# A change to a kernel

A Trainium2 kernel in raw Bass. Each change is traced through the code before it is run; then its result is given, and at the end why.

## The inputs

From the reference program:

~~~python
D_MODEL = 2048
BATCH = 1
SEQ = 256
DEPTH = 2
CHUNK = 64
EPS = 1e-6
N_BRANCH = 3
BRANCH_WIDTH = D_MODEL // 2
S5_WIDTH = BRANCH_WIDTH
S5_GROUP = 16
S5_GROUPS = S5_WIDTH // S5_GROUP
S5_STATE = 64
S5_BLOCK = 128
SSD_INNER = BRANCH_WIDTH
SSD_HEAD_DIM = 64
SSD_HEADS = SSD_INNER // SSD_HEAD_DIM
SSD_GROUPS = 2
SSD_STATE = 128
SSD_CONV = 4
SSD_CONV_DIM = SSD_INNER + 2 * SSD_GROUPS * SSD_STATE
ATT_HEAD_DIM = 64
ATT_HEADS = BRANCH_WIDTH // ATT_HEAD_DIM
ATT_KV_HEADS = 4
ATT_REP = ATT_HEADS // ATT_KV_HEADS
ATT_WIDTH = ATT_HEADS * ATT_HEAD_DIM
ATT_KV_WIDTH = ATT_KV_HEADS * ATT_HEAD_DIM
WINDOW = 128
WINDOW_CHUNKS = WINDOW // CHUNK
ROT_DIM = ATT_HEAD_DIM // 4
ROPE_THETA = 500000.0
IN_SIZES = (S5_WIDTH, S5_WIDTH, SSD_INNER, SSD_CONV_DIM, SSD_HEADS,
            ATT_WIDTH, ATT_KV_WIDTH, ATT_KV_WIDTH, ATT_WIDTH, N_BRANCH * D_MODEL)
D_IN = sum(IN_SIZES)
kernel_name = "hybrid_s5_ssd_swa_gated_trunk"
~~~

The reference program's inputs, by name, type and shape:

~~~text
x: float32 [1, 256, 2048]
norm_w: float32 [2, 2048]
w_in: float32 [2, 2048, 13328]
s5_a_re: float32 [2, 64, 64]
s5_a_im: float32 [2, 64, 64]
s5_b_re: float32 [2, 64, 64, 16]
s5_b_im: float32 [2, 64, 64, 16]
s5_c_re: float32 [2, 64, 16, 64]
s5_c_im: float32 [2, 64, 16, 64]
s5_d: float32 [2, 1024]
s5_log_dt: float32 [2, 64]
s5_w_glu: float32 [2, 1024, 1024]
s5_b_glu: float32 [2, 1024]
ssd_conv_w: float32 [2, 4, 1536]
ssd_conv_b: float32 [2, 1536]
ssd_dt_bias: float32 [2, 16]
ssd_a_log: float32 [2, 16]
ssd_d: float32 [2, 16]
ssd_norm_w: float32 [2, 1024]
att_q_norm: float32 [2, 64]
att_k_norm: float32 [2, 64]
att_sinks: float32 [2, 16]
w_branch: float32 [2, 3, 1024, 2048]
w_out: float32 [2, 2048, 2048]
~~~

## The kernel

This version passes the check below. Parts that the changes do not touch are left out, as marked.

~~~python
import math
from contextlib import ExitStack
import numpy as np
import concourse.bass as bass
from concourse import mybir
F32 = mybir.dt.float32
F32R = mybir.dt.float32r
ALU = mybir.AluOpType
ACT = mybir.ActivationFunctionType
AX = mybir.AxisListType
P = 128
D_MODEL, TOK, DEPTH = 2048, 256, 2
KT = D_MODEL // P
BW = D_MODEL // 2
BT = BW // P
# ... lines 16 to 19 left out
EPS = 1e-6
PAIR = 2048
RAW, SPLIT = 2, 2
N_BC, N_KV, N_U, N_IN, N_GATE = 0, 4, 8, 16, 48
N_SG, N_GLU, N_BR, N_OUT, N_LAYER = 96, 104, 108, 132, 148
# ... lines 25 to 29 left out
for _n, _w in (("a_re", ST), ("a_im", ST), ("log_dt", ST), ("s5_d", BT), ("b_glu", BT), ("conv", 12 * 5),
               ("ssd_norm", BT), ("ssd_d", BT), ("q_norm", 1), ("k_norm", 1), ("dt_bias", 16), ("a_log", 16),
               ("sinks", 16), ("w_dt", KT * 16), ("c_re", ST * 16), ("c_im", ST * 16)):
# ... lines 33 to 37 left out
for _n, _w in (("tri", TOK), ("strict", P), ("ident", P), ("ones", P), ("blk", P), ("rot", P), ("amask", 384),
# ... lines 39 to 49 left out
def constants():
# ... lines 51 to 55 left out
    put("tri", np.concatenate([(k[:, None] <= k[None, :]), np.ones((P, P))], 1))
    put("strict", k[:, None] > k[None, :])
    put("ident", np.eye(P))
    put("ones", np.ones((P, P)))
# ... lines 60 to 76 left out
    cos, sin = np.ones((P, TOK)), np.zeros((P, TOK))
# ... lines 78 to 86 left out
    put("eps", np.full((P, 1), EPS))
    return c
class Steps:
    def __init__(self, sem, names):
        self.sem, self.names, self.seen = sem, names, []
    def mark(self, ins, name):
        self.seen.append(name)
        ins.then_inc(self.sem, 1)
        return ins
# ... lines 96 to 100 left out
def program(nc, x, norm_w, params, consts, bdense, stream, xs_out, order):
    with ExitStack() as ctx:
        def sem(name):
            return ctx.enter_context(nc.semaphore(name))
# ... lines 105 to 115 left out
        raw = sb("raw", [P, RAW, PAIR])
        w_hi = sb("w_hi", [P, SPLIT, PAIR], F32R)
        w_lo = sb("w_lo", [P, SPLIT, PAIR], F32R)
        h_hi = sb("h_hi", [P, KT, TOK], F32R)
        h_lo = sb("h_lo", [P, KT, TOK], F32R)
# ... lines 121 to 125 left out
        nw = sb("nw", [P, DEPTH + 1, KT])
        kt = sb("kt", [P, 2, TOK])
        vt = sb("vt", [P, 2, TOK])
        rstd = sb("rstd", [P, TOK])
        ssum = sb("ssum", [P, TOK])
# ... lines 131 to 135 left out
        bgh = sb("bgh", [P, BT])
# ... lines 137 to 184 left out
        wdt_hi = al("wdt_hi", [P, KT, 16], F32R)
        wdt_lo = al("wdt_lo", [P, KT, 16], F32R)
# ... lines 187 to 189 left out
        sv = al("sv", [P, 2, TOK])
        w0[0] = work
        x_old = al("x_old", [P, KT, TOK])
        w0[0] = work
        g2_hi = al("g2_hi", [P, BT, TOK], F32R)
        g2_lo = al("g2_lo", [P, BT, TOK], F32R)
# ... lines 196 to 203 left out
        mm = ctx.enter_context(nc.psum_tensor("mm", [P, 2, 512], F32))
        bs = ctx.enter_context(nc.psum_tensor("bs", [P, 512], F32))
        by = ctx.enter_context(nc.psum_tensor("by", [P, 512], F32))
        b4 = ctx.enter_context(nc.psum_tensor("b4", [P, 512], F32))
        b5 = ctx.enter_context(nc.psum_tensor("b5", [P, 512], F32))
        b6 = ctx.enter_context(nc.psum_tensor("b6", [P, 512], F32))
# ... lines 210 to 213 left out
        gscr = nc.dram_tensor("gscr", [3 * KT, P, TOK], F32)
        kscr = nc.dram_tensor("kscr", [2, P, TOK], F32)
        landed = [sem(f"landed{i}") for i in range(RAW)]
        hi_done = sem("hi_done")
        lo_done = sem("lo_done")
        pair_done = sem("pair_done")
        spilled = [sem(f"spilled{i}") for i in range(4)]
        const_in = sem("const_in")
        x_in = [sem(f"x_in{q}") for q in range(4)]
        nw_in = sem("nw_in")
# ... lines 224 to 234 left out
        x_sum = sem("x_sum")
# ... lines 236 to 244 left out
                s = Steps(sem({"P": "pe", "V": "vec", "A": "act", "G": "pool"}[e] + {"L": "_layer", "M": "_mix", "S": "_s5"}[kind]),
                          None if order is None else order[kind + e])
                steps[kind + e] = s
        LP, LV, LA, LG = (steps["L" + e] for e in "PVAG")
        MP, MV, MA, MG = (steps["M" + e] for e in "PVAG")
        SP, SV, SA, SGp = (steps["S" + e] for e in "PVAG")
        def C(name, w=None):
            a, n = CC[name]
            return cst[:, a:a + (w or n)]
# ... lines 254 to 256 left out
        class Where:
            def __init__(self, e):
                self.e, self.b = e, {}
            def layer(self, L):
                for s in (LP, LV, LA, LG):
                    self.b[s] = self.e.snap((L + 2) * s.n)
            def tile(self, L, I, c):
                for s in (MP, MV, MA, MG):
                    self.b[s] = self.e.snap((L * 8 + I * 2 + (c + 2)) * s.n)
            def s5(self, L, I, more):
                for s in (SP, SV, SA, SGp):
                    self.b[s] = self.e.snap((L * 8 + I + (more + 2)) * s.n)
            def last_tile(self, L):
                for s in (MP, MV, MA, MG, SP, SV, SA, SGp):
                    self.b[s] = self.e.snap((L * 8 + 9) * s.n)
            def wait(self, s, name, back=0):
                self.e.wait_ge(s.sem, self.b[s] + (s.place(name) - back * s.n))
            def settle(self):
                self.e.sem_inc(passed, 1)
# ... lines 276 to 287 stand in the diff
            def load(nb, j):
                e.wait_ge(lo_done, nb + (j + 1 + RAW))
                e.dma_start(raw[:, j % RAW, :], stream[nb + (j + RAW)]).then_inc(landed[j % RAW], 16)
            with e.Fori(0, DEPTH) as L:
                with e.Fori(0, N_GATE // 2 + 1) as I:
                    nb = e.snap(L * N_LAYER + I * 2)
                    for j in range(2):
                        load(nb, j)
                with e.Fori(0, 4) as I:
                    nb = e.snap(L * N_LAYER + N_GATE + I * 12)
                    g0 = e.snap(I * 12)
                    for c in range(2):
                        W.b[MA] = e.snap((L * 8 + I * 2 + (c + 2)) * MA.n)
# ... lines 301 to 321 left out
            e.wait_ge(x_out, (DEPTH + 1) * 64)
            e.wait_ge(x_copied, 16)
        @block.gpsimd
        def _(e):
# ... lines 326 to 329 left out
            e.sem_inc(x_sum, 1)
            def sum_squares(first, tile, known):
                e.wait_ge(x_sq, first)
                e.wait_ge(x_sum, first)
                W.settle()
                e.tensor_tensor(ssum[:], ssum[:], tile, ALU.add).then_inc(x_sum, 1)
            e.memset(nw[:, DEPTH, :], 1.0).then_inc(nw_pad, 1)
            e.memset(ssum[:], 0.0).then_inc(x_sum, 1)
            for m in range(KT):
                e.wait_ge(x_sq, m + 1)
                e.wait_ge(x_sum, m + 2)
                e.tensor_tensor(ssum[:], ssum[:], proj[:, 16 + m, :], ALU.add).then_inc(x_sum, 1)
            def s5_tile(L, I, more, between):
# ... lines 343 to 348 left out
                def turns(j):
# ... lines 350 to 357 left out
                    SGp.mark(e.tensor_scalar(tA[:], C("iota"), cur5[:, j:1 + j], ROUND, ALU.mult, ALU.add), f"ta{j}")
                    SGp.mark(e.tensor_scalar(tB[:], C("iota"), cur5[:, 4 + j:5 + j], 0.0, ALU.mult, ALU.add), f"tb{j}")
# ... lines 360 to 366 left out
                    SGp.mark(e.tensor_scalar(tA[:], C("iota"), cur5[:, 8 + j:9 + j], 0.0, ALU.mult, ALU.add), f"te{j}")
# ... lines 368 to 377 left out
                for r in range(2):
                    SGp.mark(e.tensor_tensor(bz[:, r], bd[:, r * 64:r * 64 + 64].unsqueeze(1).broadcast_to([P, 8, 64]),
                                             C("bmask").unsqueeze(2).broadcast_to([P, 8, 64]), ALU.mult), f"bz{r}")
                W.wait(SP, "C3", 1)
                for g in range(2):
                    rows = slice(64 * g, 64 * g + 64)
                    for r, nm in enumerate(("c_re", "c_im")):
# ... lines 385 to 397 left out
            with e.Fori(0, DEPTH) as L:
                W.layer(L)
                lw = e.snap(L * N_LAYER + RAW + 2)
                e.wait_ge(lo_done, lw)
# ... lines 402 to 404 left out
                W.wait(LA, "prep_end")
                W.wait(LP, "k_rot")
# ... lines 407 to 460 left out
                e.wait_ge(x_sum, e.snap(L * 17 + 18))
                W.wait(LP, "ss")
                W.settle()
                e.memset(ssum[:], 0.0).then_inc(x_sum, 1)
                with e.Fori(0, 4) as I:
                    for j in range(4):
                        e.wait_ge(x_sq, e.snap(L * 16 + I * 4 + (17 + j)))
                        e.wait_ge(x_sum, e.snap(L * 17 + I * 4 + (19 + j)))
                        W.settle()
                        e.tensor_tensor(ssum[:], ssum[:], proj[:, bass.ds(I * 4 + (16 + j), 1), :].rearrange("p a b -> p (a b)"),
                                        ALU.add).then_inc(x_sum, 1)
        @block.scalar
        def _(e):
            W = Where(e)
            for s in (LA, MA, SA):
# ... lines 476 to 479 left out
            def hi(nb, j):
                if isinstance(nb, int):
                    e.wait_ge(landed[j % RAW], 16 * (j // RAW + 1))
                    e.wait_ge(pair_done, nb + (j + 1))
                else:
                    e.wait_ge(landed[j % RAW], nb[1] + 16 * (j // RAW))
                    e.wait_ge(pair_done, nb[0] + (j + 1))
                e.activation(w_hi[:, j % SPLIT, :], raw[:, j % RAW, :], ACT.Copy).then_inc(hi_done, 1)
            def start(L, off, I=None, g=0):
                if I is None:
                    return e.snap(L * N_LAYER + off), e.snap((L * (N_LAYER // RAW) + (off // RAW + 1)) * 16)
                return e.snap(L * N_LAYER + I * g + off), e.snap((L * (N_LAYER // RAW) + I * (g // RAW) + (off // RAW + 1)) * 16)
            def inv_sqrt(S_, name, out, logs, v, wait):
                wait()
                S_.mark(e.activation(logs, v, ACT.Ln), name + "_ln")
                W.wait(S_, name + "_ln")
                S_.mark(e.activation(out, logs, ACT.Exp, scale=-0.5), name + "_r")
            for m in range(KT):
# ... lines 498 to 516 stand in the diff
                        LA.mark(e.activation(wdt_hi[:], PR("w_dt", 0, KT * 16).rearrange("p (k c) -> p k c", k=KT), ACT.Copy), "wdt_hi")
                        LA.mark(e.activation(bgh[:], PR("b_glu", 0, BT), ACT.Copy, scale=0.5), "bgh")
                        W.wait(LV, "s5_ax")
                        LA.mark(e.activation(sp[:, 2, :], sp[:, 1, :], ACT.Tanh, scale=0.5), "s5_tanh")
                    if n == 1:
                        W.wait(LV, "turn_abs")
                        LA.mark(e.activation(sp[:, 5, :], sp[:, 3, :], ACT.Sin, scale=TWO_PI / 2), "s5_sin")
                        LA.mark(e.activation(sp[:, 6, :], sp[:, 4, :], ACT.Sin, scale=-TWO_PI / 2, bias=C("half_pi")), "s5_cos")
                    if n == 5:
                        W.wait(LV, "dt_abs")
                        LA.mark(e.activation(sd[:, 2, :], sd[:, 1, :], ACT.Exp, scale=-1.0), "dt_exp")
                    if n == 6:
                        W.wait(LV, "k_raw")
                        LA.mark(e.activation(kk[:, 0, :], kt[:].rearrange("p a b -> p (a b)"), ACT.Square), "k_sq")
                    if 4 <= n < 8:
# ... lines 532 to 535 left out
                        LA.mark(e.activation(bt[:], kk[:, 2, 0:TOK] if t % 2 == 0 else kk[:, 2, TOK:], ACT.Tanh, scale=0.5), f"bc_tanh{t}")
                    if n == 8:
                        inv_sqrt(LA, "k", kk[:, 0, :], kk[:, 1, :], kk[:, 3, :], lambda: W.wait(LV, "k_v"))
                    if n == 13:
                        W.wait(LV, "k_fin")
                        e.dma_start(kscr.rearrange("a p t -> p a t"), kt[:]).then_inc(k_out, 16)
                        LA.mark(e.activation(small[:, 12:13], C("half_pi"), ACT.Copy), "prep_end")
                def sines(j):
# ... lines 544 to 549 left out
                    SA.mark(e.activation(tab[:, j % 2, 0, :], zabs[:], ACT.Sin, scale=-TWO_PI, bias=C("half_pi")), f"cos{j}")
# ... lines 551 to 556 left out
                with e.Fori(0, 4) as I:
                    nb = start(L, N_IN, I, 8)
                    W.s5(L, I, 0)
                    for s in range(8):
                        hi(nb, s + 2)
# ... lines 562 to 571 left out
                with e.Fori(0, 4) as I:
                    nb = start(L, N_GATE, I, 12)
                    W.s5(L, I, 4)
                    for c in range(2):
# ... lines 576 to 578 left out
                        def sum_decays(h):
                            W.wait(MG, "cur1")
                            W.wait(MP, "diff0" if h else "diff1", 0 if h else 1)
                            for q, (nm, b) in enumerate((("strict", 0), ("ones", 1), ("strict", 1))):
                                MA.mark(e.activation(m1[:, q, :], C(nm), ACT.Copy, scale=cc[:, 16 + 2 * b + h:17 + 2 * b + h]),
# ... lines 584 to 605 left out
                        for t in range(6):
# ... lines 607 to 611 left out
                            hi(nb, s + 2)
# ... lines 613 to 617 left out
                            if t == 1:
                                inv_sqrt(MA, "q", qh[:], rq[:], rv[:], lambda: W.wait(MV, "q_v"))
# ... lines 620 to 658 left out
                def sg_tanh(j):
# ... lines 660 to 662 left out
                    LA.mark(e.activation(tsg[:, j % 2], proj[:, SG + 2 * j:SG + 2 * j + 2, :], ACT.Tanh, scale=0.5), f"sg_t{j}")
                def ssd_hi(q):
                    W.wait(LV, f"ssd_w{q}")
                    LA.mark(e.activation(ys[:, XS + 2 * q:XS + 2 * q + 2, :], proj[:, Z + 2 * q:Z + 2 * q + 2, :], ACT.Copy), f"ssd_hi{q}")
                def glu_hi(j):
                    W.wait(LV, f"glu_y{j}")
                    LA.mark(e.activation(ys[:, SG + 2 * j:SG + 2 * j + 2, :], proj[:, 2 * j:2 * j + 2, :], ACT.Copy), f"glu_hi{j}")
                for n in range(12):
                    hi(nb, n + 2)
                    if n == 1:
                        LA.mark(e.activation(g2_hi[:], proj[:, 0:BT, :], ACT.Copy), "g2_hi")
                    if 1 <= n < 5:
                        q = n - 1
                        if q >= 2:
                            W.wait(LP, f"ssd_ss{q - 2}")
                        LA.mark(e.activation(ssq[:, q % 2, :], proj[:, Z + 2 * q:Z + 2 * q + 2, :].rearrange("p a b -> p (a b)"),
                                             ACT.Square), f"ssd_sq{q}")
                    if n == 5:
                        inv_sqrt(LA, "ssd", acc[:, 0, :], nrm[:, 1, :], nrm[:, 0, :], lambda: W.wait(LV, "ssd_v"))
# ... lines 682 to 685 left out
                    if n >= 8:
# ... lines 687 to 690 left out
                        for a in range(2):
                            m = 2 * j + a
                            LA.mark(e.activation(tg[:, j % 2, a, :], mm[:, n % 2, a * 256:a * 256 + 256], ACT.Tanh, scale=0.25,
# ... lines 694 to 703 left out
                with e.Fori(0, 2) as I:
                    nb = start(L, N_BR, I, 12)
                    for j in range(12):
                        hi(nb, j + 2)
                        for a in range(2):
                            u = 2 * j + a
                            if u % 3 == 2:
# ... lines 711 to 713 left out
                                e.activation(h_hi[:, bass.ds(I * 8 + m, 1), :], acc[:, m % 2, :], ACT.Copy).then_inc(merged_hi, 1)
                with e.Fori(0, 4) as I:
                    nb = start(L, N_OUT, I, 4)
                    for j in range(4):
                        hi(nb, j + 2)
# ... lines 719 to 723 left out
        def _(e):
# ... lines 725 to 727 left out
            e.sem_inc(lo_done, RAW)
            e.sem_inc(summed, 5)
            def lo(nb, j):
                e.wait_ge(hi_done, nb + (j + 1))
                e.tensor_tensor(w_lo[:, j % SPLIT, :], raw[:, j % RAW, :], w_hi[:, j % SPLIT, :].bitcast(F32),
                                ALU.subtract).then_inc(lo_done, 1)
# ... lines 734 to 737 left out
            def newton(S, nm, y, t, v):
                W.wait(S_A[S], nm + "_r")
                S.mark(tt_(t, y, y, ALU.mult), nm + "_n1")
                W.wait(S, nm + "_n1")
                S.mark(tt_(t, t, v, ALU.mult), nm + "_n2")
                W.wait(S, nm + "_n2")
                S.mark(e.tensor_scalar(t, t, -0.5, 1.5, ALU.mult, ALU.add), nm + "_n3")
                W.wait(S, nm + "_n3")
                S.mark(tt_(y, y, t, ALU.mult), nm + "_n4")
                W.wait(S, nm + "_n4")
            S_A = {LV: LA, MV: MA}
            e.wait_ge(nw_in, 16)
            for m in range(KT):
# ... lines 751 to 757 stand in the diff
                e.wait_ge(x_w, e.snap((L + 1) * 16))
                for q in range(4):
# ... lines 760 to 769 stand in the diff
                    count[0] += 1
                    LV.mark(ins, name)
                    W.wait(LV, name)
                def S(k):
                    return sp[:, k, :]
                a_re, a_im = PR("a_re", 0, ST), PR("a_im", 0, ST)
                def s5_angles():
                    e.wait_ge(par_in, e.snap((L + 1) * 16))
                    W.wait(LA, "s5_dt")
                    chain(tt_(S(1), a_re, S(0), ALU.mult), "s5_ax")
                    chain(tt_(S(3), a_im, S(0), ALU.mult))
                    chain(e.tensor_scalar(S(4), S(3), INV_2PI, ROUND, ALU.mult, ALU.add))
                    chain(e.tensor_scalar(S(4), S(4), ROUND, None, ALU.subtract))
# ... lines 783 to 791 left out
                def s5_gamma():
                    W.wait(LA, "s5_tanh")
# ... lines 794 to 797 left out
                    W.wait(LA, "s5_cos")
# ... lines 799 to 833 left out
                def dt_softplus():
                    W.wait(LA, "dt_exp")
# ... lines 836 to 851 left out
                        W.wait(S_, nm + f"{sft - 1}")
                        S_.mark(e.scalar_tensor_tensor(dst[:, sft:TOK], src[:, 0:TOK - sft], wcol(3 - sft), dst[:, sft:TOK],
                                                       ALU.mult, ALU.add), nm + f"{sft}")
                def bc_dst(t):
                    return kk[:, 2, 0:TOK] if t % 2 == 0 else kk[:, 2, TOK:]
                ktf = flat(kt[:])
                def twice(a):
                    return a.unsqueeze(1).broadcast_to([P, 2, TOK])
                def two(a):
                    return a.rearrange("p (a b) -> p a b", a=2)
                nb = e.snap(L * N_LAYER)
                for n in range(16):
                    if n == 8:
# ... lines 865 to 870 stand in the diff
                    elif n < 6:
                        LV.mark(tt_(kt[:, n - 4, :], bank, rstd[:], ALU.mult), "k_raw" if n == 5 else "in4")
                    elif n < 8:
                        for t in range(2):
                            ins = e.tensor_scalar(vt[:, t, (n - 6) * 128:(n - 5) * 128], mm[:, n % 2, t * 128:t * 128 + 128],
                                                  rtok[:, t:t + 1], None, ALU.mult)
                        LV.mark(ins, f"in{n}")
                    else:
                        LV.mark(tt_(proj[:, U + n - 8, :], bank, rstd[:], ALU.mult), f"in{n}")
# ... lines 880 to 891 stand in the diff
                    if n == 2:
                        s5_gamma()
                    if n in (3, 4):
                        c_gamma(n - 3)
                    if n == 5:
                        W.wait(LP, "dt")
                        for t in range(2):
                            LV.mark(tt_(sd[:, 0, t * 16:t * 16 + 16], b6[:, 256 + t * 16:272 + t * 16], PR("dt_bias", 0, 16), ALU.add),
                                    f"dt_x{t}")
                        W.wait(LV, "dt_x1")
                        chain(e.scalar_tensor_tensor(D(1), D(0), -1.0, D(0), ALU.mult, ALU.max), "dt_abs")
                    if 5 <= n < 9:
                        t = n - 5
                        W.wait(LA, f"bc_tanh{t}")
# ... lines 906 to 912 left out
                    if n == 8:
                        W.wait(LP, "k_ss")
                        LV.mark(e.tensor_scalar(kk[:, 3, :], b7[:], 1.0 / HD, EPS, ALU.mult, ALU.add), "k_v")
                    if n == 9:
                        newton(LV, "k", kk[:, 0, :], kk[:, 1, :], kk[:, 3, :])
                        chain(e.scalar_tensor_tensor(kk[:, 1, :], ktf, PR("k_norm"), kk[:, 0, :], ALU.mult, ALU.mult), "kn")
                    if n == 10:
                        for g in range(2):
                            W.wait(LP, f"G{g}")
                            b = (b4, b5)[g]
                            tri = C("tri", P)
# ... lines 924 to 926 left out
                    if n == 12:
                        LV.mark(tt_(two(kk[:, 0, :]), two(kk[:, 1, :]), twice(C("cos")), ALU.mult), "k_c")
                        W.wait(LP, "k_rot")
                        chain(tt_(two(kk[:, 3, :]), two(b6[:]), twice(C("sin")), ALU.mult))
                        chain(tt_(ktf, kk[:, 0, :], kk[:, 3, :], ALU.add), "k_fin")
                        chain(e.tensor_scalar(small[:, 9:10], C("half_pi"), 0.0, None, ALU.mult), "prep_end")
                W.wait(LV, "in15")
                W.settle()
                def s5_halves(I, more):
                    bu = b4[:].rearrange("p (a b) -> p a b", a=2)
                    p2 = prod2[:]
                    def back(j):
# ... lines 939 to 941 left out
                        W.wait(SP, f"C{j - 2}" if j >= 2 else f"C{j + 2}", 0 if j >= 2 else 1)
# ... lines 943 to 981 left out
                with e.Fori(0, 4) as I:
# ... lines 983 to 985 left out
                    for s in range(8):
                        e.wait_ge(pair_done, nb + (s + 3))
                        tt_(flat(proj[:, bass.ds(I * 8 + (16 + s), 1), :]), mm[:, s % 2, 0:256], rstd[:], ALU.mult)
# ... lines 989 to 1003 left out
                        lo(nb, s + 2)
# ... lines 1005 to 1027 left out
                e.wait_ge(lo_done, e.snap(L * N_LAYER + N_GATE + 2 + RAW))
                W.settle()
                with e.Fori(0, 4) as I:
# ... lines 1031 to 1034 left out
                    for c in range(2):
# ... lines 1036 to 1044 left out
                        def att_scores(h):
                            W.wait(MP, f"A1_{h}")
                            W.wait(MA, "pes0" if h else "pes1", 0 if h else 1)
                            MV.mark(e.scalar_tensor_tensor(sc[:], b7[:, 0:384], HD ** -0.5, C("amask"), ALU.mult, ALU.add), f"sc{h}")
# ... lines 1049 to 1060 left out
                        for t in range(6):
# ... lines 1062 to 1064 left out
                            MV.mark(tt_(gt[:, s % 4, :], mm[:, s % 2, 0:256], rstd[:], ALU.mult), f"gt{t}")
# ... lines 1066 to 1069 left out
                            if t == 1:
                                W.wait(MP, "q_ss")
                                MV.mark(e.tensor_scalar(rv[:], b7[:, 0:256], 1.0 / HD, EPS, ALU.mult, ALU.add), "q_v")
# ... lines 1073 to 1098 left out
                            lo(nb, s + 2)
# ... lines 1100 to 1102 left out
                            if t == 2:
                                W.wait(MV, "qn")
                                MV.mark(tt_(qh[:], qn[:], C("cos"), ALU.mult), "q_c")
                                st_make(0)
                                W.wait(MP, "q_rot")
                                MV.mark(tt_(rq[:], b7[:, 256:512], C("sin"), ALU.mult), "q_s")
# ... lines 1109 to 1150 left out
                            if t == 1:
                                newton(MV, "q", qh[:], rq[:], rv[:])
# ... lines 1153 to 1162 left out
                def ssd_lo(q):
                    W.wait(LA, f"ssd_hi{q}")
                    LV.mark(tt_(ys[:, Z + 2 * q:Z + 2 * q + 2, :], proj[:, Z + 2 * q:Z + 2 * q + 2, :],
                                ys[:, XS + 2 * q:XS + 2 * q + 2, :].bitcast(F32), ALU.subtract), f"ssd_lo{q}")
                def glu_lo(j):
                    W.wait(LA, f"glu_hi{j}")
                    LV.mark(tt_(ys[:, 2 * j:2 * j + 2, :], proj[:, 2 * j:2 * j + 2, :],
                                ys[:, SG + 2 * j:SG + 2 * j + 2, :].bitcast(F32), ALU.subtract), f"glu_lo{j}")
                for n in range(12):
                    if n < 8:
                        e.wait_ge(pair_done, nb + (n + 3))
                        LV.mark(tt_(proj[:, SG + n, :], mm[:, n % 2, 0:256], rstd[:], ALU.mult), "sg_out" if n == 7 else f"sg{n}")
                    else:
# ... lines 1176 to 1179 left out
                        pairs = slice(SG + 2 * j, SG + 2 * j + 2)
                        W.wait(LA, f"sg_t{j}")
                        LV.mark(e.scalar_tensor_tensor(proj[:, pairs, :], tsg[:, j % 2], 1.0, proj[:, pairs, :], ALU.add, ALU.mult), f"sg_b{j}")
                        W.wait(LA, f"glu_t{2 * j + 1}")
                    lo(nb, n + 2)
                    if n == 2:
                        W.wait(LA, "g2_hi")
                        LV.mark(tt_(g2_lo[:], proj[:, 0:BT, :], g2_hi[:].bitcast(F32), ALU.subtract), "g2_lo")
                    if n == 5:
# ... lines 1189 to 1191 left out
                        W.wait(LP, "ssd_ss3")
                        LV.mark(e.tensor_scalar(nrm[:, 0, :], b4[:, 0:256], 1.0 / BW, EPS, ALU.mult, ALU.add), "ssd_v")
                    if n == 6:
                        newton(LV, "ssd", acc[:, 0, :], nrm[:, 1, :], nrm[:, 0, :])
# ... lines 1196 to 1212 left out
                with e.Fori(0, 2) as I:
# ... lines 1214 to 1217 left out
                    for j in range(12):
                        e.wait_ge(pair_done, nb + (j + 3))
                        e.wait_ge(gate_in[j % 2], gb + 16 * (j // 2))
                        for a in range(2):
# ... lines 1222 to 1229 left out
                            ins = e.scalar_tensor_tensor(dst, gin[:, j % 2, a, :], 1.0, mm[:, j % 2, a * 256:a * 256 + 256], ALU.add, ALU.mult)
                            ins.then_inc(summed, 1)
                            if b:
                                e.wait_ge(summed, sb_ + (k + 2 * b + 5))
                                ins = tt_(acc[:, m % 2, :], acc[:, m % 2, :], tmp[:], ALU.add)
                                ins.then_inc(summed, 1)
# ... lines 1236 to 1238 left out
                        lo(nb, j + 2)
                        for a in range(2):
                            u = 2 * j + a
                            m, b = u // 3, u % 3
                            if b == 2:
                                e.wait_ge(merged_hi, mb + (m + 3))
                                tt_(flat(h_lo[:, bass.ds(I * 8 + m, 1), :]), acc[:, m % 2, :],
                                    flat(h_hi[:, bass.ds(I * 8 + m, 1), :]).bitcast(F32), ALU.subtract).then_inc(merged_lo, 1)
                W.settle()
                e.wait_ge(nw_pad, 1)
                with e.Fori(0, 4) as I:
                    nb = e.snap(L * N_LAYER + N_OUT + I * 4)
                    e.wait_ge(x_back, e.snap((L + 1) * 16))
                    for j in range(4):
                        e.wait_ge(pair_done, nb + (j + 3))
                        x_tile = flat(proj[:, bass.ds(I * 4 + j, 1), :])
                        tt_(x_tile, mm[:, j % 2, 0:256], flat(x_old[:, bass.ds(I * 4 + j, 1), :]), ALU.add).then_inc(x_new, 1)
                        e.wait_ge(x_new, e.snap(L * 16 + I * 4 + (j + 1)))
                        W.settle()
                        e.tensor_scalar(flat(proj[:, bass.ds(I * 4 + j + 32, 1), :]), x_tile,
                                        flat(nw[:, bass.ds(L + 1, 1), bass.ds(I * 4 + j, 1)]), None, ALU.mult).then_inc(x_w, 1)
                        lo(nb, j + 2)
        @block.tensor
        def _(e):
            W = Where(e)
            for s in (LP, MP, SP):
                e.sem_inc(s.sem, 2 * s.n)
            e.sem_inc(pair_done, SPLIT)
            def prod3(out, whi, wlo, xhi, xlo, start, stop):
                e.matmul(out, whi, xlo, start=start, stop=False)
                e.matmul(out, wlo, xhi, start=False, stop=False)
                return e.matmul(out, whi, xhi, start=False, stop=stop)
            def pair(nb, j, before=None):
                e.wait_ge(lo_done, nb + (j + 1 + RAW))
                for k in range(KT):
                    if before and k % 4 == 0:
                        before(k // 4)
                    w = slice(k * P, k * P + P)
                    ins = prod3(mm[:, j % 2, 0:256], w_hi[:, j % 2, w], w_lo[:, j % 2, w], h_hi[:, k, :], h_lo[:, k, :],
                                k == 0, k == KT - 1)
                ins.then_inc(pair_done, 1)
            def units(nb, j, sides, before=None):
                e.wait_ge(lo_done, nb + (j + 1 + RAW))
                for a in (1, 0) if before else (0, 1):
                    if before and a == 0:
                        before()
                    xhi, xlo = sides[a]
                    for k in range(BT):
                        w = slice((a * BT + k) * P, (a * BT + k + 1) * P)
# ... lines 1288 to 1304 stand in the diff
                            for k in range(KT):
                                w, tok = slice(k * P, k * P + P), slice(t * P, t * P + P)
                                ins = prod3(mm[:, n % 2, tok], h_hi[:, k, tok], h_lo[:, k, tok], w_hi[:, n % 2, w], w_lo[:, n % 2, w],
                                            k == 0, k == KT - 1)
                        ins.then_inc(pair_done, 1)
# ... lines 1310 to 1315 stand in the diff
                        LP.mark(ins, "rtok")
                    if n == 3:
                        W.wait(LV, "wdt_lo")
                        for k in range(KT):
                            ins = prod3(b6[0:16, 0:256], wdt_hi[:, k, :], wdt_lo[:, k, :], h_hi[:, k, :], h_lo[:, k, :],
                                        k == 0, k == KT - 1)
                        LP.mark(ins, "dt_t")
                    if n == 5:
                        W.wait(LV, "dt_s")
                        W.settle()
                        for t in range(2):
                            ins = e.matmul(b6[:, 256 + t * 16:272 + t * 16], sv[0:16, 0, t * P:t * P + P], C("ident")[0:16, 0:16],
                                           start=True, stop=True)
                        LP.mark(ins, "dt")
                    if n == 7:
                        W.wait(LA, "k_sq")
                        LP.mark(e.matmul(b7[:], C("blk"), kk[:, 0, :], start=True, stop=True), "k_ss")
                    if n == 9:
                        W.wait(LV, "bc_silu3")
                        for g in range(2):
                            b = (b4, b5)[g]
                            e.matmul(b[:, 0:256], proj[:, BC + g, 0:P], proj[:, BC + 2 + g, :], start=True, stop=True)
                            LP.mark(e.matmul(b[:, 256:384], proj[:, BC + g, P:TOK], proj[:, BC + 2 + g, P:TOK], start=True, stop=True), f"G{g}")
                    if n == 11:
                        W.wait(LV, "kn")
                        LP.mark(e.matmul(b6[:], C("rot"), kk[:, 1, :], start=True, stop=True), "k_rot")
                def s5_products(I, more):
                    def bu(j):
                        W.wait(SGp, "bz1")
                        W.wait(SV, f"p2_{j - 1}" if j else "p2_3", 0 if j else 1)
                        for r in range(2):
                            ins = e.matmul(b4[:, r * 256:r * 256 + 256],
                                           bz[:, r, 2 * j:2 * j + 2, :].rearrange("p a b -> p (a b)"),
                                           proj[:, bass.ds(I + (U + more), 1), :].rearrange("p a b -> p (a b)"), start=True, stop=True)
                        SP.mark(ins, f"bu{j}")
                    def cs(j):
# ... lines 1352 to 1355 left out
                        for r in range(2):
                            ins = e.matmul(ps_s5[32 * j:32 * j + 32, :], cz[:, j, r, :], prod[:, j % 2, r, :],
                                           start=r == 0, stop=r == 1)
                        SP.mark(ins, f"C{j}")
# ... lines 1360 to 1383 left out
                with e.Fori(0, 4) as I:
# ... lines 1385 to 1388 left out
                    for c in range(2):
                        W.tile(L, I, c)
                        i = I * 2 + c
                        def diff(h):
# ... lines 1393 to 1396 left out
                            e.matmul(b6[:, 0:256], m1[:, 0, :], C("tri"), start=True, stop=False)
                            e.matmul(b6[:, 128:256], m1[:, 1, :], C("tri", P), start=False, stop=True)
                            MP.mark(e.matmul(b6[:, 256:384], m1[:, 2, :], C("tri", P), start=True, stop=True), f"diff{h}")
                        def ssd_y(h):
# ... lines 1401 to 1403 left out
                            rows = slice(64 * h, 64 * h + 64)
                            e.matmul(ps_ssd[rows, :], xdt[:, 0, h, :], stt_[:, 0:256], start=True, stop=False)
                            MP.mark(e.matmul(ps_ssd[rows, 128:256], xdt[:, 1, h, :], stt_[:, 256:384], start=False, stop=True), f"ys{h}")
                        def a1(h):
# ... lines 1408 to 1413 left out
                            rows = slice(64 * h, 64 * h + 64)
                            e.matmul(b7[:, 0:128], qh[rows, 0:P], kcur[rows, 0:P], start=True, stop=True)
                            MP.mark(e.matmul(b7[:, 128:384], qh[rows, P:TOK], kcur[rows, :], start=True, stop=True), f"A1_{h}")
                        def a2(h):
                            W.wait(MA, f"pn1{h}")
                            W.wait(MA, f"pt{h ^ 1}", 0 if h else 1)
                            for q in range(3):
                                ins = e.transpose(b5[:, q * P:q * P + P], pr[:, q * P:q * P + P], C("ident"))
                            MP.mark(ins, f"A2_{h}")
                        def a3(h):
                            W.wait(MA, f"pt{h}")
                            W.wait(MV, "yv")
                            rows = slice(64 * h, 64 * h + 64)
                            e.matmul(ps_att[rows, :], vcur[:, 0, :], pt[:, h, 0:256], start=True, stop=False)
                            MP.mark(e.matmul(ps_att[rows, 128:256], vcur[:, 1, :], pt[:, h, 256:384], start=False, stop=True), f"A3_{h}")
                        def halfway(t):
                            def stage(q):
                                if q == 2 and t == 1:
# ... lines 1432 to 1434 left out
                                    MP.mark(e.matmul(b7[:, 0:256], C("blk"), tq[:], start=True, stop=True), "q_ss")
                                if q == 2 and t == 4:
                                    a1(1)
                                if q == 2 and t == 3:
                                    W.wait(MV, "qn")
                                    MP.mark(e.matmul(b7[:, 256:512], C("rot"), qn[:], start=True, stop=True), "q_rot")
# ... lines 1441 to 1443 left out
                        for t in range(6):
                            s = 6 * c + t
                            pair(nb, s, halfway(t))
                            if t == 1:
                                W.wait(MV, "xc")
                                W.wait(MA, "ex1", 1)
                                for a in range(2):
                                    ins = e.transpose(b6[:, a * P:a * P + P], xc[:, a * P:a * P + P], C("ident"))
                                MP.mark(ins, "xT")
# ... lines 1453 to 1481 left out
                for n in range(12):
# ... lines 1483 to 1488 left out
                    if 2 <= n < 6:
                        q = n - 2
                        W.wait(LA, f"ssd_sq{q}")
                        for a in range(2):
                            ins = e.matmul(b4[:, 0:256], C("ones"), ssq[:, q % 2, a * 256:a * 256 + 256],
                                           start=(q == 0 and a == 0), stop=(q == 3 and a == 1))
                        LP.mark(ins, f"ssd_ss{q}")
                sides = [(ys[:, SG:SG + BT, :], ys[:, U:U + BT, :]), (ys[:, XS:XS + BT, :], ys[:, Z:Z + BT, :]),
                         (ys[:, AG:AG + BT, :], ys[:, Q:Q + BT, :])]
# ... lines 1498 to 1506 left out
                with e.Fori(0, 4) as I:
                    nb = e.snap(L * N_LAYER + N_OUT + I * 4)
                    for j in range(4):
                        pair(nb, j, (lambda q: e.wait_ge(merged_lo, e.snap(L * KT + (4 * q + 4)))) if j == 0 else None)
# ... lines 1511 to 1518 left out
INPUTS = ("x", "norm_w", "params", "consts", "bdense", "stream")
def lay_out(i):
    f = np.float32
    def tiles(a, n):
        return a.reshape(DEPTH, n, P).transpose(0, 2, 1)
    def states(a):
        return a.reshape(DEPTH, ST, 2, S5_STATE).transpose(0, 2, 3, 1).reshape(DEPTH, P, ST)
    def rows(a):
        return np.broadcast_to(a[:, None, :], (DEPTH, P, a.shape[1]))
    w_in = i["w_in"].reshape(DEPTH, KT, P, -1)
    at = {}
    o = 0
    for n, w in (("u", BW), ("sg", BW), ("z", BW), ("xs", BW), ("bc", 512), ("dt", 16), ("q", BW), ("k", 256), ("v", 256),
                 ("ag", BW), ("gates", 3 * D_MODEL)):
        at[n] = o
        o += w
    par = {
        "a_re": states(i["s5_a_re"]), "a_im": states(i["s5_a_im"]),
        "log_dt": states(np.broadcast_to(i["s5_log_dt"][:, :, None], (DEPTH, S5_GROUPS, S5_STATE))),
        "s5_d": tiles(i["s5_d"], BT), "b_glu": tiles(i["s5_b_glu"], BT),
        "conv": np.concatenate([i["ssd_conv_w"], i["ssd_conv_b"][:, None]], 1).reshape(DEPTH, 5, 12, P).transpose(0, 3, 2, 1)
        .reshape(DEPTH, P, 60),
        "ssd_norm": tiles(i["ssd_norm_w"], BT),
        "ssd_d": tiles(np.repeat(i["ssd_d"], HD, axis=1), BT),
        "q_norm": np.tile(i["att_q_norm"], (1, 2))[:, :, None], "k_norm": np.tile(i["att_k_norm"], (1, 2))[:, :, None],
        "dt_bias": rows(i["ssd_dt_bias"]), "a_log": rows(i["ssd_a_log"]), "sinks": rows(i["att_sinks"]),
        "w_dt": w_in[:, :, :, at["dt"]:at["dt"] + 16].transpose(0, 2, 1, 3).reshape(DEPTH, P, KT * 16),
        "c_re": i["s5_c_re"].reshape(DEPTH, ST, 2, 16, 64).transpose(0, 2, 4, 1, 3).reshape(DEPTH, P, ST * 16),
        "c_im": i["s5_c_im"].reshape(DEPTH, ST, 2, 16, 64).transpose(0, 2, 4, 1, 3).reshape(DEPTH, P, ST * 16),
    }
    params = np.empty((DEPTH, P, NPP), f)
# ... lines 1550 to 1552 left out
    bdense = b.reshape(DEPTH, BT, 8, S5_STATE, 2, S5_GROUP).transpose(0, 1, 2, 5, 4, 3).reshape(DEPTH, BT, P, 2 * S5_STATE)
    stream = np.empty((DEPTH, N_LAYER, P, PAIR), f)
    def full(n, w4, col):
        stream[:, n] = w4[:, :, :, col:col + P].transpose(0, 2, 1, 3).reshape(DEPTH, P, PAIR)
    def unit(n, a, w4, col):
        stream[:, n, :, a * 1024:a * 1024 + 1024] = w4[:, :, :, col:col + P].transpose(0, 2, 1, 3).reshape(DEPTH, P, 1024)
# ... lines 1559 to 1563 left out
    for at_pair, n in ((N_U, "u"), (N_SG, "sg"), (N_IN, "z"), (N_IN + 8, "xs"), (N_IN + 16, "q"), (N_IN + 24, "ag")):
        for m in range(BT):
            full(at_pair + m, w_in, at[n] + m * P)
    for m in range(KT):
        for k, br in enumerate(BRANCHES):
            full(N_GATE + 3 * m + k, w_in, at["gates"] + br * D_MODEL + m * P)
    glu = i["s5_w_glu"].reshape(DEPTH, BT, P, BW)
    for m in range(BT):
        unit(N_GLU + m // 2, m % 2, glu, m * P)
    for m in range(KT):
        for k, br in enumerate(BRANCHES):
            u = 3 * m + k
            unit(N_BR + u // 2, u % 2, i["w_branch"][:, br].reshape(DEPTH, BT, P, D_MODEL), m * P)
    w_out = i["w_out"].reshape(DEPTH, KT, P, D_MODEL)
    for m in range(KT):
        full(N_OUT + m, w_out, m * P)
    stream = stream.reshape(DEPTH * N_LAYER, P, PAIR)
    return {
        "x": np.ascontiguousarray(i["x"][0].T.reshape(KT, P, TOK).transpose(1, 0, 2)),
        "norm_w": np.ascontiguousarray(i["norm_w"].reshape(DEPTH, KT, P).transpose(2, 0, 1)),
        "params": params, "consts": constants(), "bdense": np.ascontiguousarray(bdense),
        "stream": np.concatenate([stream, stream[:RAW]]),
    }
def declare(nc, arrays):
    args = [nc.dram_tensor(f"in_{n}", arrays[n].shape, F32, kind="ExternalInput").ap() for n in INPUTS]
    return args + [nc.dram_tensor("out_0", (DEPTH + 1, P, KT, TOK), F32, kind="ExternalOutput").ap()]
def kernel(**inputs):
# ... lines 1591 to 1598 left out
    y = r.results[0]["out_0"][DEPTH]
    return np.ascontiguousarray(y.transpose(1, 0, 2).reshape(D_MODEL, TOK).T)[None]
~~~

## The check

Each version is built for the chip and then run in the instruction-level simulator with its race detector on. The run must end, and the outputs must be finite and agree with the reference within bounds. A version can fail by a data race, a semaphore race, a deadlock, NaN or inf, wrong values, a read of memory that it has not written, or a refusal by the build. The simulator fills memory that was never written with NaN and refuses most reads of bytes that still belong to an earlier tile.

## Change 1, to the kernel above

~~~diff
--- before.py
+++ after.py
@@ -276,12 +276,11 @@
         block = ctx.enter_context(nc.Block())
         @block.sync
         def _(e):
+            e.dma_start(nw[:, 0:DEPTH, :], norm_w).then_inc(nw_in, 16)
             for q in range(4):
                 e.dma_start(proj[:, 4 * q:4 * q + 4, :], x[:, 4 * q:4 * q + 4, :]).then_inc(x_in[q], 16)
-                if q == 0:
-                    e.dma_start(nw[:, 0:DEPTH, :], norm_w).then_inc(nw_in, 16)
-            for j in range(RAW):
-                e.dma_start(raw[:, j, :], stream[j]).then_inc(landed[j], 16)
+                if q < RAW:
+                    e.dma_start(raw[:, q, :], stream[q]).then_inc(landed[q], 16)
             e.dma_start(cst[:], consts).then_inc(const_in, 16)
             e.dma_start(xs_out[0], x).then_inc(x_copied, 16)
             W = Where(e)
@@ -498,19 +497,21 @@
                 if m % 4 == 0:
                     e.wait_ge(x_in[m // 4], 16)
                 e.activation(proj[:, 16 + m, :], proj[:, m, :], ACT.Square).then_inc(x_sq, 1)
-            hi(0, 0)
-            hi(0, 1)
+                if m == 3:
+                    hi(0, 0)
+                if m == 7:
+                    hi(0, 1)
             with e.Fori(0, DEPTH) as L:
                 W.layer(L)
                 e.wait_ge(pair_done, e.snap(L * N_LAYER + SPLIT))
                 for q in range(4):
                     e.wait_ge(x_w, e.snap(L * 16 + (4 * q + 4)))
                     LA.mark(e.activation(h_hi[:, 4 * q:4 * q + 4, :], proj[:, 32 + 4 * q:36 + 4 * q, :], ACT.Copy), f"xhi{q}")
-                inv_sqrt(LA, "rs", rstd[:], sv[:, 1, :], sv[:, 0, :], lambda: W.wait(LV, "rs_v"))
                 nb = start(L, 0)
                 for n in range(16):
                     hi(nb, n + 2)
                     if n == 0:
+                        inv_sqrt(LA, "rs", rstd[:], sv[:, 1, :], sv[:, 0, :], lambda: W.wait(LV, "rs_v"))
                         e.wait_ge(par_in, e.snap((L + 1) * 16))
                         LA.mark(e.activation(sp[:, 0, :], PR("log_dt", 0, ST), ACT.Exp), "s5_dt")
                         LA.mark(e.activation(sd[:, 6, 0:16], PR("a_log", 0, 16), ACT.Exp), "exp_a")
@@ -751,7 +752,8 @@
                 if m % 4 == 0:
                     e.wait_ge(x_in[m // 4], 16)
                 e.tensor_scalar(proj[:, 32 + m, :], proj[:, m, :], nw[:, 0, m:m + 1], None, ALU.mult).then_inc(x_w, 1)
-            lo(0, 0)
+                if m == 7:
+                    lo(0, 0)
             lo(0, 1)
             with e.Fori(0, DEPTH) as L:
                 W.layer(L)
@@ -760,10 +762,6 @@
                     W.wait(LA, f"xhi{q}")
                     LV.mark(tt_(h_lo[:, 4 * q:4 * q + 4, :], proj[:, 32 + 4 * q:36 + 4 * q, :],
                                 h_hi[:, 4 * q:4 * q + 4, :].bitcast(F32), ALU.subtract), f"xlo{q}")
-                    if q == 0:
-                        W.wait(LP, "ss")
-                        LV.mark(e.tensor_scalar(sv[:, 0, :], b4[:, 0:TOK], 1.0 / D_MODEL, EPS, ALU.mult, ALU.add), "rs_v")
-                newton(LV, "rs", rstd[:], sv[:, 1, :], sv[:, 0, :])
                 count = [0]
                 def chain(ins, name=None):
                     name = name or f"c{count[0]}"
@@ -865,6 +863,11 @@
                         e.wait_ge(x_out, e.snap((L + 1) * 64))
                         W.settle()
                     e.wait_ge(pair_done, nb + (n + 3))
+                    if n == 0:
+                        lo(nb, n + 2)
+                        W.wait(LP, "ss")
+                        LV.mark(e.tensor_scalar(sv[:, 0, :], b4[:, 0:TOK], 1.0 / D_MODEL, EPS, ALU.mult, ALU.add), "rs_v")
+                        newton(LV, "rs", rstd[:], sv[:, 1, :], sv[:, 0, :])
                     bank = mm[:, n % 2, 0:256]
                     if n < 4:
                         LV.mark(tt_(proj[:, BC + n, :], bank, rstd[:], ALU.mult), f"in{n}")
@@ -880,12 +883,14 @@
                     if n == 4:
                         W.wait(LP, "dt_t")
                         LV.mark(tt_(sv[0:16, 0, :], b6[0:16, 0:256], rstd[0:16, :], ALU.mult), "dt_s")
-                    lo(nb, n + 2)
+                    if n:
+                        lo(nb, n + 2)
                     if n == 0:
                         s5_angles()
-                    if n == 1:
+                    if n == 2:
                         W.wait(LP, "rtok")
                         chain(e.tensor_copy(rtok[:], b5[:, 0:2]), "rtok")
+                    if n == 1:
                         W.wait(LA, "wdt_hi")
                         LV.mark(tt_(wdt_lo[:], PR("w_dt", 0, KT * 16).rearrange("p (k c) -> p k c", k=KT), wdt_hi[:].bitcast(F32),
                                     ALU.subtract), "wdt_lo")
@@ -1288,17 +1293,15 @@
                         ins = prod3(mm[:, j % 2, a * 256:a * 256 + 256], w_hi[:, j % 2, w], w_lo[:, j % 2, w],
                                     xhi[:, k, :], xlo[:, k, :], k == 0, k == BT - 1)
                 ins.then_inc(pair_done, 1)
-            e.wait_ge(const_in, 16)
             with e.Fori(0, DEPTH) as L:
                 W.layer(L)
                 xs = e.snap(L * 17 + 18)
                 def first(q):
-                    if q == 0:
-                        e.wait_ge(x_sum, xs)
-                        LP.mark(e.matmul(b4[:, 0:TOK], C("ones"), ssum[:], start=True, stop=True), "ss")
                     W.wait(LV, f"xlo{q}")
                 nb = e.snap(L * N_LAYER)
                 for n in range(16):
+                    if n == 2:
+                        W.wait(LV, "in0")
                     if n in (6, 7):
                         e.wait_ge(lo_done, nb + (n + 1 + RAW))
                         for t in range(2):
@@ -1310,6 +1313,10 @@
                     else:
                         pair(nb, n, first if n == 0 else None)
                     if n == 0:
+                        e.wait_ge(const_in, 16)
+                        e.wait_ge(x_sum, xs)
+                        LP.mark(e.matmul(b4[:, 0:TOK], C("ones"), ssum[:], start=True, stop=True), "ss")
+                    if n == 1:
                         W.wait(LV, "rs_n4")
                         for t in range(2):
                             ins = e.matmul(b5[:, t:t + 1], rstd[:, t * P:t * P + P], C("ident", 1), start=True, stop=True)
~~~

### Trace

1. Hunks, in order.
- SP: `nw` DMA moves first. `raw` slots 0 and 1 load after `x` quarters 0 and 1. Touches `nw_in`, `x_in`, `landed`.
- ACT prologue: `hi(0, 0)` moves to m=3 and `hi(0, 1)` to m=7. Touches `w_hi`, `hi_done`.
- ACT layer: `inv_sqrt(... "rs")` moves behind `hi(nb, 2)`. Touches `sv`, `rstd`.
- DVE prologue: `lo(0, 0)` moves to m=7.
- DVE layer: `rs_v` and `newton` move into n=0, after `lo(nb, 2)` and before `in0`. The `rtok` copy moves from n=1 to n=2. Touches `b4`, `sv`, `rstd`, `b5`.
- PE: the `const_in` wait and `ss` move behind pair 0. The `rtok` matmuls move behind pair 1. Pair 2 gains a wait on `in0`.

2. SP and ACT prologue. Can `hi(0, 0)` at m=3 stall the load that it needs? It waits `landed[0]` >= 16 and `pair_done` >= 1. The load of slot 0 has no wait in front of it, and PE adds SPLIT=2 to `pair_done` before its loop. `hi(0, 1)` needs `landed[1]` >= 16 and `pair_done` >= 2, which are met the same way. The `x` quarters 2 and 3 are issued by SP with no wait, so the later squares proceed. The next increment of `landed[0]` comes from `load(0, 0)`, which waits `lo_done` >= 3. That is the initial 2 plus `lo(0, 0)`, and this instruction waited for `hi_done` >= 1, so the increment is ordered after ACT's wait. Slot 1 is the same with 4. Neither a hang nor a mixed semaphore count arises here.

3. DVE prologue. `lo(0, 0)` at m=7 waits `hi_done` >= 1. ACT reaches that after four squares, which depend only on `x_in[0]`. Then DVE goes on to m=8..15 and `lo(0, 1)` waits `hi_done` >= 2. ACT waits for no `x_w` before the layer loop, so no cycle exists. Increments of `x_w` still total 16 before the loop. The multiply reads `nw[:, 0, ...]` behind `e.wait_ge(nw_in, 16)`, unchanged.

4. Layer 0, start on each engine. ACT makes `xhi0..3` and DVE `xlo0..3`. DVE no longer stops at q=0 for `ss`. PE pair 0 waits `lo_done` >= 3 and, at k=0,4,8,12, `xlo0..3`. It needs no `rstd`, so it finishes and `pair_done` becomes 3.
ACT then runs `hi(nb, 2)`: `pair_done` >= 3, and `landed[0]` >= 16+16=32. SP issues that load at `lo_done` >= 3, so it arrives. `hi_done` becomes 3.
DVE n=0 waits `pair_done` >= 3, then `lo(nb, 2)` waits `hi_done` >= 3, satisfied. Then it waits `ss`. PE issues `ss` right after pair 0 with `const_in` and `x_sum` >= 18. Pool's count is 1 + 1 + 16 = 18. DVE writes `rs_v`; ACT, standing at n=0, takes Ln and Exp; DVE runs newton and `in0`. Had `inv_sqrt` stayed ahead of `hi(nb, 2)`, DVE's `lo` would hang, but the diff places `hi` first.

5. Deadlock around `rtok` and `in0`. PE: pair 0, `ss`, pair 1 (needs `lo_done` >= 4, already there), `rtok` (needs `rs_n4`), wait `in0`, pair 2 (needs `lo_done` >= 5, from the early `lo`). DVE reaches `rs_n4` and `in0` without pair 2 or `rtok`. At n=1 DVE waits `pair_done` >= 4, which pair 1 gives, then `in1`, `lo(nb, 3)`, whose `hi_done` >= 4 follows from ACT's `hi(nb, 3)` at n=1. ACT gets there after `s5_tanh`, which waits `s5_ax`. DVE's `s5_angles()` comes in n=0 after `in0` and needs `s5_dt`, which ACT issues before that wait. At n=2 DVE waits `pair_done` >= 5 and then `rtok`, already issued before pair 2. The chain runs to the end.

6. Bank 0 of `mm`. Previously `lo(nb, 2)` followed the read of bank 0, so `lo_done` >= 5 protected it. Now the increment precedes `in0`. Can pair 2 overwrite or collide with the read? `if n == 2: W.wait(LV, "in0")` precedes `pair(nb, n, ...)`, and `in0` is marked on the reading instruction itself, so completion is covered. Pair 1 writes bank 1 only. For n=1, `lo(nb, 3)` still follows `in1`, so pair 3 keeps the old guard; n=15 likewise.

7. `w_lo[:, 0]` and `w_hi[:, 0]` in the early `lo(nb, 2)`. Pair 0 reads both; DVE writes `w_lo` after `pair_done` >= 3 and ACT writes `w_hi` after the same count. Each n still does exactly one `lo`: `if n == 0` early, `if n:` late. Thus `lo_done` totals 2+2+148 = 152 at layer 1, and pair 0 there needs 151, pair 1 needs 152.

8. `b4` and `b5`. `ss` writes `b4` while DVE may run `lo`, which touches SBUF. DVE reads `b4` behind `W.wait(LP, "ss")`. The next printed writer of `b4` is `G0`, behind `bc_silu3`, which is later on DVE. The `b5` columns are copied at n=2 behind `rtok`, and the next `b5` use is `G1`, behind the same wait. The first printed use of `rtok[...]` as a scalar is n=6, and `chain` waits for the copy. In layer 1, `ss` follows pair 0, whose `xlo` waits place it after the earlier DVE readers of `b4`.

9. Constants. With the wait moved, does anything read `cst` early? PE's first uses are `C("ones")` in `ss`, then `C("ident", 1)`, both behind `const_in`. ACT first uses `C("half_pi")` at n=1, after its `rs_v` wait, which descends from `ss`. DVE's constants come after `ss` too. Pool waits `prep_end` and `k_rot` before its printed uses. Prologue squares, copies and `xlo` read no constant.

10. `sv`, `rstd` and `ssum` across layers. `sv` and `wdt_hi` sit in work space with `x_old`. ACT writes `sv[:, 1]`, `rstd` and `wdt_hi` only after `rs_v`, which DVE issues after its `x_old` reads and its own `xlo` steps. `dt_s` rewrites `sv[0:16, 0]` at n=4, after `newton` waited `rs_n4`. `in0` reads `rstd` after that wait, which matters because the Trainium skill's Vector engine page says back-to-back dependence needs a semaphore. Pool clears `ssum` only after `W.wait(LP, "ss")`; for L=1 PE waits 35, which is 18+17, and no further increment passes that guard.

11. Step positions. The marks changed order inside LV, not inside LA or LP, and their number is the same. `s.place(name)` looks names up in an order handed to `program`; the lines that gather it are left out, and both emitted order and names come from the same code. Each step semaphore is raised by one engine. The need for `settle()` is not visible; the new waits resemble pairs of waits used elsewhere without it.

12. Weighing. Arithmetic is unchanged, and every moved producer still precedes its consumer by a wait. The riskiest new access is DVE's read of `mm` bank 0 in `in0` after `lo_done` has already released pair 2; it is closed by `W.wait(LV, "in0")` ahead of pair 2. Remaining doubt lies in unseen lines that could have leaned on the earlier `ss` or `rtok`. The forecast is a pass.

Verdict before the run: it passes the check (chance of passing: 87 in 100).

### Result

The version passed the check. It also gave the right result on a Trainium2 chip.

## Why change 1 passed

A near version failed with a data race:

~~~text
PsumBankConflict: PSUM bank conflict (core 0): PE WRITE(mm) and the earlier DVE READ(mm) both use PSUM bank 0, partitions 0-31, and nothing orders them: the earlier instruction is DVE instruction #28 and engine PE is only synchronized with DVE instructions through #27.
Prior Instruction I-2891 : DVE TensorTensor wait:S[pair_done]>=R[DVE_tmp_2888] out=[dt.float32@proj_54_set+12288:[[13312, 128], [1, 256]]] in=[dt.float32@mm_set:[[1024, 128], [1, 256]], dt.float32@rstd_61_set:[[256, 128], [1, 256]]] op=AluOpType.mult  update:S[vec_layer]++1
[cut]
~~~

From that version to this one (the hunks that bear on the fault; 6 others are left out):

~~~diff
--- before.py
+++ after.py
@@ -866,4 +864,9 @@
                         W.settle()
                     e.wait_ge(pair_done, nb + (n + 3))
+                    if n == 0:
+                        lo(nb, n + 2)
+                        W.wait(LP, "ss")
+                        LV.mark(e.tensor_scalar(sv[:, 0, :], b4[:, 0:TOK], 1.0 / D_MODEL, EPS, ALU.mult, ALU.add), "rs_v")
+                        newton(LV, "rs", rstd[:], sv[:, 1, :], sv[:, 0, :])
                     bank = mm[:, n % 2, 0:256]
                     if n < 4:
@@ -881,10 +884,12 @@
                         W.wait(LP, "dt_t")
                         LV.mark(tt_(sv[0:16, 0, :], b6[0:16, 0:256], rstd[0:16, :], ALU.mult), "dt_s")
-                    lo(nb, n + 2)
+                    if n:
+                        lo(nb, n + 2)
                     if n == 0:
                         s5_angles()
-                    if n == 1:
+                    if n == 2:
                         W.wait(LP, "rtok")
                         chain(e.tensor_copy(rtok[:], b5[:, 0:2]), "rtok")
+                    if n == 1:
                         W.wait(LA, "wdt_hi")
                         LV.mark(tt_(wdt_lo[:], PR("w_dt", 0, KT * 16).rearrange("p (k c) -> p k c", k=KT), wdt_hi[:].bitcast(F32),
@@ -1270,44 +1275,32 @@
                 return e.matmul(out, whi, xhi, start=False, stop=stop)
             def pair(nb, j, before=None):
-                e.wait_ge(hi_done, nb + (j + 1))
+                e.wait_ge(lo_done, nb + (j + 1 + RAW))
                 for k in range(KT):
                     if before and k % 4 == 0:
                         before(k // 4)
                     w = slice(k * P, k * P + P)
-                    e.matmul(mm[:, j % 2, 0:256], w_hi[:, j % 2, w], h_lo[:, k, :], start=k == 0, stop=False)
-                    e.matmul(mm[:, j % 2, 0:256], w_hi[:, j % 2, w], h_hi[:, k, :], start=False, stop=False)
-                e.wait_ge(lo_done, nb + (j + 1 + RAW))
-                for k in range(KT):
-                    w = slice(k * P, k * P + P)
-                    ins = e.matmul(mm[:, j % 2, 0:256], w_lo[:, j % 2, w], h_hi[:, k, :], start=False, stop=k == KT - 1)
+                    ins = prod3(mm[:, j % 2, 0:256], w_hi[:, j % 2, w], w_lo[:, j % 2, w], h_hi[:, k, :], h_lo[:, k, :],
+                                k == 0, k == KT - 1)
                 ins.then_inc(pair_done, 1)
             def units(nb, j, sides, before=None):
-                e.wait_ge(hi_done, nb + (j + 1))
-                for n, a in enumerate((1, 0) if before else (0, 1)):
+                e.wait_ge(lo_done, nb + (j + 1 + RAW))
+                for a in (1, 0) if before else (0, 1):
                     if before and a == 0:
                         before()
                     xhi, xlo = sides[a]
-                    bank = mm[:, j % 2, a * 256:a * 256 + 256]
                     for k in range(BT):
                         w = slice((a * BT + k) * P, (a * BT + k + 1) * P)
-                        e.matmul(bank, w_hi[:, j % 2, w], xlo[:, k, :], start=k == 0, stop=False)
-                        e.matmul(bank, w_hi[:, j % 2, w], xhi[:, k, :], start=False, stop=False)
-                    if n == 0:
-                        e.wait_ge(lo_done, nb + (j + 1 + RAW))
-                    for k in range(BT):
-                        w = slice((a * BT + k) * P, (a * BT + k + 1) * P)
-                        ins = e.matmul(bank, w_lo[:, j % 2, w], xhi[:, k, :], start=False, stop=k == BT - 1)
+                        ins = prod3(mm[:, j % 2, a * 256:a * 256 + 256], w_hi[:, j % 2, w], w_lo[:, j % 2, w],
+                                    xhi[:, k, :], xlo[:, k, :], k == 0, k == BT - 1)
                 ins.then_inc(pair_done, 1)
-            e.wait_ge(const_in, 16)
             with e.Fori(0, DEPTH) as L:
                 W.layer(L)
                 xs = e.snap(L * 17 + 18)
                 def first(q):
-                    if q == 0:
-                        e.wait_ge(x_sum, xs)
-                        LP.mark(e.matmul(b4[:, 0:TOK], C("ones"), ssum[:], start=True, stop=True), "ss")
                     W.wait(LV, f"xlo{q}")
                 nb = e.snap(L * N_LAYER)
                 for n in range(16):
+                    if n == 2:
+                        W.wait(LV, "in0")
                     if n in (6, 7):
                         e.wait_ge(lo_done, nb + (n + 1 + RAW))
~~~

The tightest place is bank 0 of `mm`. In the passing kernel DVE issued `lo(nb, 2)` after `in0`, so the `lo_done` wait of pair 2 also covered the bank read. The change issues `lo(nb, 2)` before `in0`. Now `lo_done` >= 5 says nothing about that read, and `if n == 2: W.wait(LV, "in0")` restores the order.

The near version's message shows the same pair of accesses. Its `pair` began on `e.wait_ge(hi_done, nb + (j + 1))` and wrote the bank before waiting for `lo_done`. ACT's `hi(nb, 2)` waits for the weights and `pair_done`, never for DVE's bank read. DVE's earlier instructions number 16 multiplies, 2 `lo`, 4 `xlo`, 1 `rs_v` and 4 newton steps, 27 in all. So #27 is `rs_n4`, which PE awaited for `rtok`, and #28 is `in0`, unordered. The PE write is likely pair 2's first matmul, since the message gives it no number.

Here `pair` starts on `lo_done`, which guards pair 3 and later because their `lo` still follows the bank read. Pair 2 needs the explicit wait as well. The PSUM page makes the rule a chip matter: two engines in one bank and quadrant at once raise an error, so order must be explicit.

The trace in hindsight. The forecast was right. Step 6 decided it: it named the early release of bank 0 and closed it with the wait on `in0`; steps 4 and 5 showed that neither this wait nor the early `lo` makes a cycle. Step 7's 152 recounts as 2 + 2 + 148, and step 10's 35 as 18 + 17. Step 11 rested on left-out lines for the step order and on a likeness for `settle()`; the pass settles both for the simulator, and the correct chip run shows no harm there. The doubt in step 12 about unseen users of `ss` and `rtok` is settled in the same way.

To carry over. When a semaphore increment that also frees a PSUM bank moves ahead of the read of that bank, or the writer starts on another semaphore, look for a wait on the reading instruction itself, or on a later compute instruction of its engine, before the next write to the bank.
